# Expert FFN pipeline: where the second expert's routing mask, selection matmul and index computation sit in the hand-ordered schedule

A Trainium2 kernel in Tile, reviewed for correctness before it was run.

## The reference

~~~python
import math
import jax, jax.numpy as jnp
from jax import lax
import numpy as np
D_MODEL = 1024
BATCH = 1
SEQ = 1024
DEPTH = 1
S5_GROUP = 16
S5_WIDTH = D_MODEL // 4
S5_GROUPS = S5_WIDTH // S5_GROUP
S5_STATE = 64
S5_DT_MIN = 1e-3
S5_DT_MAX = 1e-1
LRU_WIDTH = D_MODEL // 2
LRU_BLOCK = 64
LRU_BLOCKS = LRU_WIDTH // LRU_BLOCK
LRU_CONV = 4
LRU_C = 8.0
GLA_HEADS = 4
GLA_DK = 64
GLA_DV = 64
GLA_QK = GLA_HEADS * GLA_DK
GLA_WIDTH = GLA_HEADS * GLA_DV
GLA_RANK = 16
GLA_TAU = 16.0
GLA_CHUNK = 64
N_BRANCH = 3
N_EXPERTS = 16
EXPERT_FF = 2 * D_MODEL
CAPACITY_FACTOR = 2
EPS = 1e-6
OFF_S5 = 0
OFF_LRU = OFF_S5 + S5_WIDTH
OFF_Q = OFF_LRU + LRU_WIDTH
OFF_K = OFF_Q + GLA_QK
OFF_V = OFF_K + GLA_QK
OFF_OG = OFF_V + GLA_WIDTH
OFF_ALR = OFF_OG + GLA_WIDTH
OFF_GATE = OFF_ALR + 2 * GLA_RANK
IN_WIDTH = OFF_GATE + N_BRANCH * D_MODEL
kernel_name = "hybrid_bidir_s5_rglru_gla_ec"
def rms_norm(x, g):
    x32 = x.astype(jnp.float32)
    y = x32 * lax.rsqrt(jnp.mean(x32 * x32, axis=-1, keepdims=True) + EPS)
    return (y * g.astype(jnp.float32)).astype(x.dtype)
def _lin_combine(e_i, e_j):
    a_i, b_i = e_i
    a_j, b_j = e_j
    return a_j * a_i, a_j * b_i + b_j
def _cplx_combine(e_i, e_j):
    ar_i, ai_i, br_i, bi_i = e_i
    ar_j, ai_j, br_j, bi_j = e_j
    return (ar_j * ar_i - ai_j * ai_i,
            ar_j * ai_i + ai_j * ar_i,
            ar_j * br_i - ai_j * bi_i + br_j,
            ar_j * bi_i + ai_j * br_i + bi_j)
def s5_direction(ug, lam_re, lam_im, log_dt, b_re, b_im, c_re, c_im, reverse):
    seq = ug.shape[1]
    lr = jnp.minimum(lam_re, -1e-4)
    dt = jnp.exp(log_dt)[:, None]
    mag = jnp.exp(lr * dt)
    ang = lam_im * dt
    a_re = mag * jnp.cos(ang)
    a_im = mag * jnp.sin(ang)
    den = lr * lr + lam_im * lam_im
    k_re = (((a_re - 1) * lr + a_im * lam_im) / den)[..., None]
    k_im = ((a_im * lr - (a_re - 1) * lam_im) / den)[..., None]
    bb_re = k_re * b_re - k_im * b_im
    bb_im = k_re * b_im + k_im * b_re
    bu_re = jnp.einsum('bsgh,gph->bsgp', ug, bb_re)
    bu_im = jnp.einsum('bsgh,gph->bsgp', ug, bb_im)
    shp = (1, seq) + a_re.shape
    ar = jnp.broadcast_to(a_re, shp)
    ai = jnp.broadcast_to(a_im, shp)
    _, _, x_re, x_im = lax.associative_scan(
        _cplx_combine, (ar, ai, bu_re, bu_im), reverse=reverse, axis=1)
    return (jnp.einsum('bsgp,ghp->bsgh', x_re, c_re)
            - jnp.einsum('bsgp,ghp->bsgh', x_im, c_im))
def s5_mixer(u, lam_re, lam_im, log_dt, b_re, b_im, c_re, c_im, d, w_glu):
    bsz, seq, _ = u.shape
    ug = u.reshape(bsz, seq, S5_GROUPS, S5_GROUP)
    y = d.reshape(S5_GROUPS, S5_GROUP) * ug
    for di in range(2):
        y = y + s5_direction(ug, lam_re[di], lam_im[di], log_dt[di], b_re[di], b_im[di],
                             c_re[di], c_im[di], reverse=(di == 1))
    y = y.reshape(bsz, seq, S5_WIDTH)
    z = jax.nn.gelu(y)
    return z * jax.nn.sigmoid(z @ w_glu)
def rg_lru_direction(xc, w_a, b_a, w_x, b_x, lam, reverse):
    bsz, seq, _ = xc.shape
    xr = xc.reshape(bsz, seq, LRU_BLOCKS, LRU_BLOCK)
    r = jax.nn.sigmoid(jnp.einsum('bsnc,ncd->bsnd', xr, w_a).reshape(bsz, seq, LRU_WIDTH) + b_a)
    i = jax.nn.sigmoid(jnp.einsum('bsnc,ncd->bsnd', xr, w_x).reshape(bsz, seq, LRU_WIDTH) + b_x)
    log_a = -LRU_C * r * jax.nn.softplus(-lam)
    a = jnp.exp(log_a)
    mult = jnp.sqrt(jnp.maximum(-jnp.expm1(2 * log_a), 0))
    _, h = lax.associative_scan(_lin_combine, (a, mult * (i * xc)), reverse=reverse, axis=1)
    return h
def rg_lru_mixer(xb, conv_w, conv_b, w_a, b_a, w_x, b_x, lam):
    pad = (LRU_CONV // 2, LRU_CONV - 1 - LRU_CONV // 2)
    xc = lax.conv_general_dilated(
        xb, conv_w[:, None, :], window_strides=(1,), padding=[pad],
        dimension_numbers=('NWC', 'WIO', 'NWC'), feature_group_count=LRU_WIDTH) + conv_b
    h = rg_lru_direction(xc, w_a[0], b_a[0], w_x[0], b_x[0], lam[0], reverse=False)
    return h + rg_lru_direction(xc, w_a[1], b_a[1], w_x[1], b_x[1], lam[1], reverse=True)
def gla_direction(q, k, v, g, strict):
    bsz, seq, nh, _ = q.shape
    n_chunk = seq // GLA_CHUNK
    def chunks(t):
        return t.reshape(bsz, n_chunk, GLA_CHUNK, nh, t.shape[-1]).transpose(0, 3, 1, 2, 4)
    q, k, v, g = chunks(q), chunks(k), chunks(v), chunks(g)
    bcum = jnp.cumsum(g.astype(jnp.float32), axis=3)
    b_last = bcum[:, :, :, -1:, :]
    q_dec = q * jnp.exp(bcum)
    k_dec = k * jnp.exp(-bcum)
    mask = jnp.tril(jnp.ones((GLA_CHUNK, GLA_CHUNK), dtype=bool), -1 if strict else 0)
    scores = jnp.where(mask, jnp.einsum('bhnid,bhnjd->bhnij', q_dec, k_dec), 0.0)
    o_intra = jnp.einsum('bhnij,bhnjv->bhniv', scores, v)
    chunk_kv = jnp.einsum('bhnjd,bhnjv->bhndv', k * jnp.exp(b_last - bcum), v)
    decay = jnp.exp(b_last[:, :, :, 0, :])
    def step(state, inp):
        dec, kv = inp
        return dec[..., None] * state + kv, state
    init = jnp.zeros((bsz, nh, GLA_DK, GLA_DV), chunk_kv.dtype)
    _, prev = lax.scan(step, init, (jnp.moveaxis(decay, 2, 0), jnp.moveaxis(chunk_kv, 2, 0)))
    prev = jnp.moveaxis(prev, 0, 2)
    o = o_intra + jnp.einsum('bhnid,bhndv->bhniv', q_dec, prev)
    return o.transpose(0, 2, 3, 1, 4).reshape(bsz, seq, nh, GLA_DV).astype(v.dtype)
def gla_mixer(q, k, v, og, alr, w_alpha, b_alpha, norm_g):
    bsz, seq, _ = q.shape
    shp = (bsz, seq, GLA_HEADS, GLA_DK)
    q = q.reshape(shp) * (GLA_DK ** -0.5)
    k = k.reshape(shp)
    v = v.reshape(bsz, seq, GLA_HEADS, GLA_DV)
    g_f = jax.nn.log_sigmoid(alr[..., :GLA_RANK] @ w_alpha[0] + b_alpha[0]).reshape(shp) / GLA_TAU
    g_b = jax.nn.log_sigmoid(alr[..., GLA_RANK:] @ w_alpha[1] + b_alpha[1]).reshape(shp) / GLA_TAU
    o_f = gla_direction(q, k, v, g_f, strict=False)
    fl = lambda t: jnp.flip(t, axis=1)
    o_b = fl(gla_direction(fl(q), fl(k), fl(v), fl(g_b), strict=True))
    o = rms_norm(o_f + o_b, norm_g)
    return o.reshape(bsz, seq, GLA_WIDTH) * jax.nn.silu(og)
def ec_ffn(hn, w_router, w_gate, w_up, w_down):
    bsz, seq, d = hn.shape
    cap = CAPACITY_FACTOR * seq // N_EXPERTS
    probs = jax.nn.softmax((hn @ w_router).astype(jnp.float32), axis=-1)
    gate, idx = lax.top_k(jnp.swapaxes(probs, 1, 2), cap)
    xe = jax.vmap(lambda t, i: t[i])(hn, idx)
    hid = jax.nn.silu(jnp.einsum('becd,edf->becf', xe, w_gate)) * jnp.einsum('becd,edf->becf', xe, w_up)
    ye = jnp.einsum('becf,efd->becd', hid, w_down) * gate.astype(hn.dtype)[..., None]
    return jax.vmap(lambda i, y: jnp.zeros((seq, d), y.dtype).at[i.reshape(-1)].add(y.reshape(-1, d)))(idx, ye)
def setup_inputs(seed: int = 0) -> dict:
    key = jax.random.key(seed)
    ks = iter(jax.random.split(key, 40))
    def nrm(shape, scale):
        return scale * jax.random.normal(next(ks), shape, jnp.float32)
    L = DEPTH
    G, P, H = S5_GROUPS, S5_STATE, S5_GROUP
    n = jnp.arange(P, dtype=jnp.float32)
    log_dt = jax.random.uniform(next(ks), (L, 2, G), jnp.float32,
                                math.log(S5_DT_MIN), math.log(S5_DT_MAX))
    a_c = jax.random.uniform(next(ks), (L, 2, LRU_WIDTH), jnp.float32, 0.9, 0.999)
    a = a_c ** (1.0 / LRU_C)
    return dict(
        x=nrm((BATCH, SEQ, D_MODEL), 1.0),
        mix_norm_g=1.0 + nrm((L, D_MODEL), 0.02),
        w_in=nrm((L, D_MODEL, IN_WIDTH), D_MODEL ** -0.5),
        s5_lam_re=-0.5 + nrm((L, 2, G, P), 0.01),
        s5_lam_im=math.pi * n + nrm((L, 2, G, P), 0.01),
        s5_log_dt=log_dt,
        s5_b_re=nrm((L, 2, G, P, H), (2 * H) ** -0.5),
        s5_b_im=nrm((L, 2, G, P, H), (2 * H) ** -0.5),
        s5_c_re=nrm((L, 2, G, H, P), (2 * P) ** -0.5),
        s5_c_im=nrm((L, 2, G, H, P), (2 * P) ** -0.5),
        s5_d=nrm((L, S5_WIDTH), 1.0),
        s5_w_glu=nrm((L, S5_WIDTH, S5_WIDTH), S5_WIDTH ** -0.5),
        lru_conv_w=nrm((L, LRU_CONV, LRU_WIDTH), LRU_CONV ** -0.5),
        lru_conv_b=nrm((L, LRU_WIDTH), 0.01),
        lru_w_a=nrm((L, 2, LRU_BLOCKS, LRU_BLOCK, LRU_BLOCK), LRU_BLOCK ** -0.5),
        lru_b_a=nrm((L, 2, LRU_WIDTH), 0.01),
        lru_w_x=nrm((L, 2, LRU_BLOCKS, LRU_BLOCK, LRU_BLOCK), LRU_BLOCK ** -0.5),
        lru_b_x=nrm((L, 2, LRU_WIDTH), 0.01),
        lru_lam=jnp.log(a) - jnp.log1p(-a),
        gla_w_alpha=nrm((L, 2, GLA_RANK, GLA_QK), GLA_RANK ** -0.5),
        gla_b_alpha=nrm((L, 2, GLA_QK), 0.1),
        gla_norm_g=1.0 + nrm((L, GLA_DV), 0.02),
        w_up_s5=nrm((L, S5_WIDTH, D_MODEL), S5_WIDTH ** -0.5),
        w_up_lru=nrm((L, LRU_WIDTH, D_MODEL), LRU_WIDTH ** -0.5),
        w_up_gla=nrm((L, GLA_WIDTH, D_MODEL), GLA_WIDTH ** -0.5),
        w_mix_out=nrm((L, D_MODEL, D_MODEL), D_MODEL ** -0.5),
        ffn_norm_g=1.0 + nrm((L, D_MODEL), 0.02),
        w_router=nrm((L, D_MODEL, N_EXPERTS), D_MODEL ** -0.5),
        w_exp_gate=nrm((L, N_EXPERTS, D_MODEL, EXPERT_FF), D_MODEL ** -0.5),
        w_exp_up=nrm((L, N_EXPERTS, D_MODEL, EXPERT_FF), D_MODEL ** -0.5),
        w_exp_down=nrm((L, N_EXPERTS, EXPERT_FF, D_MODEL), EXPERT_FF ** -0.5),
        final_norm_g=1.0 + nrm((D_MODEL,), 0.02),
    )
def reference(x, mix_norm_g, w_in, s5_lam_re, s5_lam_im, s5_log_dt, s5_b_re, s5_b_im,
              s5_c_re, s5_c_im, s5_d, s5_w_glu, lru_conv_w, lru_conv_b, lru_w_a, lru_b_a,
              lru_w_x, lru_b_x, lru_lam, gla_w_alpha, gla_b_alpha, gla_norm_g,
              w_up_s5, w_up_lru, w_up_gla, w_mix_out, ffn_norm_g, w_router,
              w_exp_gate, w_exp_up, w_exp_down, final_norm_g):
    bsz, seq, _ = x.shape
    h = x
    for l in range(DEPTH):
        xn = rms_norm(h, mix_norm_g[l])
        p = xn @ w_in[l]
        y_s5 = s5_mixer(p[..., OFF_S5:OFF_LRU], s5_lam_re[l], s5_lam_im[l], s5_log_dt[l],
                        s5_b_re[l], s5_b_im[l], s5_c_re[l], s5_c_im[l], s5_d[l], s5_w_glu[l])
        y_lru = rg_lru_mixer(p[..., OFF_LRU:OFF_Q], lru_conv_w[l], lru_conv_b[l], lru_w_a[l],
                             lru_b_a[l], lru_w_x[l], lru_b_x[l], lru_lam[l])
        y_gla = gla_mixer(p[..., OFF_Q:OFF_K], p[..., OFF_K:OFF_V], p[..., OFF_V:OFF_OG],
                          p[..., OFF_OG:OFF_ALR], p[..., OFF_ALR:OFF_GATE],
                          gla_w_alpha[l], gla_b_alpha[l], gla_norm_g[l])
        gates = jax.nn.sigmoid(p[..., OFF_GATE:].reshape(bsz, seq, N_BRANCH, D_MODEL))
        merged = (gates[:, :, 0] * (y_s5 @ w_up_s5[l])
                  + gates[:, :, 1] * (y_lru @ w_up_lru[l])
                  + gates[:, :, 2] * (y_gla @ w_up_gla[l]))
        h = h + merged @ w_mix_out[l]
        h = h + ec_ffn(rms_norm(h, ffn_norm_g[l]), w_router[l], w_exp_gate[l],
                       w_exp_up[l], w_exp_down[l])
    return rms_norm(h, final_norm_g)
_drawn_inputs = setup_inputs
def setup_inputs(seed=0):
    import zlib
    import numpy as np
    out = dict(_drawn_inputs(seed))
    spreads = {}
    factors = {'mix_norm_g': 3.19,
     's5_lam_re': 64.0,
     's5_lam_im': 15.378,
     's5_log_dt': 18.929,
     's5_b_re': 26.037,
     's5_b_im': 19.329,
     's5_c_re': 33.832,
     's5_c_im': 17.817,
     'lru_b_a': 41.596,
     'lru_b_x': 37.371,
     'gla_b_alpha': 3.801,
     'gla_norm_g': 7.035,
     'ffn_norm_g': 4.152,
     'final_norm_g': 8.484,
     'lru_conv_b': 3.736}
    for name, (base, spread) in spreads.items():
        noise = np.random.default_rng([zlib.crc32(name.encode()), seed]).standard_normal(out[name].shape)
        drawn = base * np.exp(spread * noise) if base else spread * noise
        out[name] = __import__('jax').numpy.asarray(drawn.astype(out[name].dtype))
    for name, factor in factors.items():
        out[name] = (out[name] * factor).astype(out[name].dtype)
    return out
~~~

## The kernel before

This version deadlocked:

~~~text
DeadlockException: Deadlock detected!
Tile tg_6610 (needed by I-6611, InstTensorTensor from kernel.py::197) is waiting for a slot of tag 'tg' (without tag= or offset=, a tile's tag is its name) of pool 'ew' (bufs=1); all of that tag's slots are held by tg_6607.
Tile xwh_6644 (needed by I-6645, InstActivation from kernel.py::45) is waiting for a slot of tag 'xwh' (without tag= or offset=, a tile's tag is its name) of pool 'ex' (bufs=6); all of that tag's slots are held by xwh_6361, xwh_6363, xwh_6574, xwh_6578, xwh_6636, xwh_6640.
Tile rawb1_6679 (needed by I-6680, InstDMACopy from kernel.py::919) is waiting for a slot of tag 'rawb1' (without tag= or offset=, a tile's tag is its name) of pool 'exb' (bufs=1); all of that tag's slots are held by rawb1_6331.
If the tiles on a line above must be live at the same time, raise bufs= for their tag or give some of them another tag.
  line 1463, in kernel: with tile.TileContext(nc) as tc:
~~~

Parts that the change does not touch are left out, as marked.

~~~python
import math
from contextlib import ExitStack
import concourse.bass as bass
import concourse.tile as tile
from concourse import mybir
from concourse._compat import with_exitstack
F32 = mybir.dt.float32
F32R = mybir.dt.float32r
BF = mybir.dt.bfloat16
I32 = mybir.dt.int32
AF = mybir.ActivationFunctionType
OP = mybir.AluOpType
PSUM = bass.MemoryType.PSUM
DRAM = bass.MemoryType.DRAM
P = 128
S = 1024
D = 1024
KT = D // P
NT = S // P
O_LRU, O_Q, O_V, O_OG, O_ALR, O_GATE = 256, 768, 1280, 1536, 1792, 1824
NE = 16
FF = 2048
EPS = 1e-6
MAGIC = 12582912.0
# ... lines 25 to 27 left out
EXP_C = [1 / 720, 1 / 120, 1 / 24, 1 / 6, 1 / 2]
# ... lines 29 to 31 left out
PI = 3.1415925
# ... lines 33 to 35 left out
def hybrid_encoder(ctx: ExitStack, tc: tile.TileContext, A, out, dbg=None):
# ... lines 37 to 39 left out
    MUL, ADD, SUB = OP.mult, OP.add, OP.subtract
# ... lines 41 to 64 left out
    consts = ctx.enter_context(tc.tile_pool(name="consts", bufs=1, side="left"))
    dpool = ctx.enter_context(tc.tile_pool(name="dscr", bufs=1, space=DRAM))
    ps1ctx = ExitStack()
    psum = ps1ctx.enter_context(tc.tile_pool(name="psum", bufs=2, space=PSUM, reuse_waits="tile"))
    def pj():
        return psum.tile([P, 2, 512], F32, name="pj", bufs=2)
    def mx():
        return psum.tile([P, 512], F32, name="mx", bufs=4)
    jp = consts.tile([P, P], I32, name="jp")
    g.iota(jp, pattern=[[1, P]], base=0, channel_multiplier=-1)
    idn = consts.tile([P, P], F32, name="idn")
    v.tensor_scalar(idn, jp, 0.0, None, op0=OP.is_equal)
    xctx, yctx, s5pctx = ExitStack(), ExitStack(), ExitStack()
    xw = xctx.enter_context(tc.tile_pool(name="xw", bufs=1, side="left", reuse_waits="tile"))
    ypool = yctx.enter_context(tc.tile_pool(name="ypool", bufs=4, side="right", reuse_waits="tile"))
    sp = s5pctx.enter_context(tc.tile_pool(name="s5p", bufs=1, side="right", reuse_waits="tile"))
    def ytile():
        return ypool.tile([P, S], F32R, name="y")
    xlctx = ExitStack()
    xload = xlctx.enter_context(tc.tile_pool(name="xload", bufs=1, side="right", reuse_waits="tile"))
    x = A["x"][0]
    X = xload.tile([P, NT, D], F32, name="X")
    def xdma(t):
        dma(X[:, t:t + 2], x[t * P:(t + 2) * P].rearrange("(t p) d -> p t d", p=P))
    def wload(src, n):
        raw = xw.tile([P, KT, P], F32, name="wraw", bufs=2)
        dma(raw[:, :n], src.rearrange("(k p) c -> p k c", p=P))
        return raw, n
    def wconv(raw, n, eng=None):
        wh = xw.tile([P, KT, P], F32R, name="wh", bufs=2)
        wl = xw.tile([P, KT, P], F32R, name="wl", bufs=2)
# ... lines 96 to 101 left out
    grow = xload.tile([KT, P], F32, name="grow")
    gmix = consts.tile([P, KT], F32, name="gmix")
    xnH = xw.tile([P, KT, S], F32R, name="xnH")
    xnL = xw.tile([P, KT, S], F32R, name="xnL")
    ss, rstd, tmp8 = (consts.tile([P, NT], F32, name=n) for n in ("ss", "rstd", "tmp8"))
    dg, first = [], []
    def sqs(t):
        for j in range(2):
            sq = xload.tile([P, D], F32, name="sq", bufs=2)
            act(sq, X[:, t + j], AF.Square, accum_out=ss[:, t + j:t + j + 1])
    def chain(t, n):
# ... lines 113 to 115 left out
        for j in range(n):
            d_ = xload.tile([P, P], F32, name="dg", bufs=NT)
# ... lines 118 to 160 left out
    rows = xload.tile([P, P], F32, name="rows")
    cols = consts.tile([P, 105], F32, name="cols")
    ldt = consts.tile([16, 2], F32, name="ldt")
# ... lines 164 to 181 left out
    B = {}
    CN = {}
    for n in ("re", "im"):
        B[n] = sp.tile([P, 16, 16], F32, name="B" + n)
        CN[n] = xload.tile([P, 4, 2, 64], F32, name="CN" + n)
# ... lines 187 to 204 left out
    def exp_acc(o, xx, shape, tag):
        a, b, c = (sp.tile(shape, F32, name=f"ea{i}") for i in range(3))
        e = sp.tile(shape, I32, name="ee")
# ... lines 208 to 221 left out
    LR, LI, DT, MAG, KRE, KIM, T0, T1 = (sp.tile(c16, F32, name=n) for n in
# ... lines 223 to 226 left out
    ldb = sp.tile([16, 2, 64], F32, name="ldb")
# ... lines 228 to 234 left out
    NL = 10
    ANG, AK, PHR, PHI, AT = (sp.tile([P, NL, 16], F32, name=n) for n in ("ANG", "AK", "PHR", "PHI", "AT"))
# ... lines 237 to 248 left out
    PWR, PWI = (sp.tile([P, 9, 16], F32, name=n) for n in ("PWR", "PWI"))
# ... lines 250 to 257 left out
    MAG8 = sp.tile(c16, F32, name="MAG8")
# ... lines 259 to 261 left out
    AM = sp.tile(c16, F32, name="AM")
    RD = sp.tile(c16, F32, name="RD")
# ... lines 264 to 283 left out
    PW = {}
    for n, src, sg in (("WR", PWR, 1), ("WI", PWI, 1), ("CR", PWR, 1), ("CI", PWI, 1), ("CN", PWI, -1)):
        t = sp.tile([P, 16, 8], F32, name="pq" + n)
# ... lines 287 to 293 left out
    HIR, HII = (sp.tile([P, 16, 8], F32, name=n) for n in ("HIR", "HII"))
    LOR, LOI = (sp.tile([P, 16, 16], F32, name=n) for n in ("LOR", "LOI"))
    t0 = sp.tile([P, 16, 8], F32, name="rt0")
    t1 = sp.tile([P, 16, 8], F32, name="rt1")
# ... lines 298 to 307 left out
    BB = {}
    for n in ("re", "im"):
        BB[n] = sp.tile([P, 16, 16], F32, name="BB" + n)
    kr = KRE[:, :, None].to_broadcast([P, 16, 16])
    ki = KIM[:, :, None].to_broadcast([P, 16, 16])
    t2, t3 = (sp.tile([P, 16, 16], F32, name=n) for n in ("rt2", "rt3"))
    cmul(g, BB["re"], BB["im"], B["re"], B["im"], kr, ki, t2, t3)
    CT, CB = {}, {}
    for n, sg in (("re", 1.0), ("im", -1.0)):
# ... lines 317 to 319 left out
        CT[n] = sp.tile([P, 16, 16], F32, name="CT" + n)
        CB[n] = sp.tile([P, 16, 32], F32, name="CB" + n)
# ... lines 322 to 347 left out
    def evac(ps, dst, n=P):
        with tc.high_priority():
            ev = xw.tile([P, S], F32, name="ev", bufs=2)
            act(ev[:n], ps.rearrange("p a b -> p (a b)")[:n], AF.Copy)
            dma(dst, ev[:n])
    UD = dpool.tile([256, 8, P], F32, name="UD")
    KD = dpool.tile([16, 16, 15, 16], F32, name="KD")
    ZD = dpool.tile([256, 8, P], F32, name="ZD")
    GD = dpool.tile([1056, S], F32, name="GD")
    VD = dpool.tile([S, 256], F32, name="VD")
    vactx = ExitStack()
    vap = vactx.enter_context(tc.tile_pool(name="vap", bufs=1, side="left", reuse_waits="tile"))
    def col_va():
        C = 288
        wv = []
        al = ytile().bitcast(F32)[:, 0:256].rearrange("p (t c) -> p t c", t=NT)
        with tc.high_priority():
            for k in range(0, KT, 2):
                raw = xw.tile([P, KT, P], F32, name="wraw", bufs=2).rearrange("p k c -> p (k c)")
# ... lines 367 to 369 left out
                wh = vap.tile([P, 2, C], F32R, name="wvh", bufs=4)
                if k < 4:
                    wl = ytile()[:, 0:2 * C].rearrange("p (k c) -> p k c", k=2)
                else:
                    wl = vap.tile([P, 2, C], F32R, name="wvl", bufs=2)
                split(wh, wl, raw)
                wv.append((wh, wl))
        for h in range(NT // 2):
# ... lines 378 to 383 left out
            with tc.high_priority():
                ev = xw.tile([P, S], F32, name="ev", bufs=2)[:, 0:512].rearrange("p (t c) -> p t c", t=2)
# ... lines 386 to 388 left out
        ev = xw.tile([P, S], F32, name="ev", bufs=2)
# ... lines 390 to 397 left out
    def gate(branch, j, pool=None):
        ps = proj(O_GATE + branch * D + j * P)
        with tc.high_priority():
            G = pool.tile([P, S], F32, name="G") if pool else xw.tile([P, S], F32, name="ev", bufs=2)
            G = G.rearrange("p (a b) -> p a b", a=2)
            act(G, ps, AF.Tanh, scale=0.5)
        return G
    def early_gate(j):
        if not early:
            early[-1] = pgctx.enter_context(tc.tile_pool(name="pgp", bufs=2, side="left", reuse_waits="tile"))
        early[j] = gate(0, j, early[-1])
    LD = dpool.tile([512, S], F32, name="LD")
    def col_s5(j):
        ps = proj(j * P)
        with tc.high_priority():
            ev = xw.tile([P, S], F32, name="ev", bufs=2)
# ... lines 414 to 430 left out
    sw = s5ctx.enter_context(tc.tile_pool(name="s5w", bufs=1, side="right", reuse_waits="tile"))
    U = sw.tile([P, 16, P], F32, name="U")
    for q in range(8):
        dma(U[q * 16:(q + 1) * 16], dram(UD, q * P, [[1024, 16], [16384, 16], [1, P]]))
    Z = sw.tile([P, 16, P], F32, name="Z")
    wg = sw.tile([P, 2, 256], F32, name="wg")
# ... lines 437 to 439 left out
    def prep(b, o):
        cs = slice(4 * b, 4 * b + 4)
        ta = sw.tile(c4, F32, name="ta")
        tb = sw.tile(c4, F32, name="tb")
        for n in ("Wre", "Wim", "Cre", "Cim"):
            o[n] = sw.tile(c4, F32, name=n)
        for n in ("Rre", "Rim"):
            o[n] = sw.tile(c4f, F32, name=n)
# ... lines 448 to 451 left out
        tc_ = sw.tile(c4, F32, name="va")
        td = sw.tile(c4, F32, name="vb")
# ... lines 454 to 463 left out
    def s5_batch(b, o):
        f4 = lambda z: z.rearrange("p c s h -> p c (s h)")
        WT = {}
        for n in ("re", "im"):
# ... lines 468 to 470 left out
            WT[n] = sw.tile(c4f, F32, name="WT" + n)
# ... lines 472 to 487 left out
        kms = sw.tile([P, 2, 4, 16], F32, name="kms")
        k0s = sw.tile([16, 4, 16], F32, name="k0s")
# ... lines 490 to 502 left out
        TO = sw.tile([P, 4, P], F32, name="TO")
# ... lines 504 to 506 left out
        SP = {}
# ... lines 508 to 515 left out
        Vr, Vi, ta, tb = (sw.tile(c4f, F32, name=n) for n in ("Vr", "Vi", "va", "vb"))
# ... lines 517 to 529 left out
        XS = {}
        for n, x0, x1, op in (("re", Vr, Vi, SUB), ("im", Vi, Vr, ADD)):
            XS[n] = sw.tile([P, 4, P + 1], F32, name="XS" + n)
# ... lines 533 to 538 left out
        Y = [mx(), mx()]
# ... lines 540 to 555 left out
    def s5_gen():
# ... lines 557 to 564 left out
        zT = sw.tile([P, 2, S], F32, name="Z")
        dma(zT, ZD.rearrange("(k p) t n -> p k (t n)", p=P))
        yield
        TT = sw.tile([P, 2, S], F32, name="U")
        for m in range(2):
            T = TT[:, m]
# ... lines 571 to 590 left out
    yp2 = mctx.enter_context(tc.tile_pool(name="yp2", bufs=4, side="right", reuse_waits="tile"))
    mp = mctx.enter_context(tc.tile_pool(name="mp", bufs=1, side="right", reuse_waits="tile"))
    merged = mp.tile([P, KT, S], F32, name="merged")
# ... lines 594 to 601 left out
    def s5_out(j):
        G = early[j] if j in early else gate(0, j)
# ... lines 604 to 608 left out
    pg2 = pg2ctx.enter_context(tc.tile_pool(name="pg2", bufs=1, side="left", reuse_waits="tile"))
    glctx = ExitStack()
    gw = glctx.enter_context(tc.tile_pool(name="gw", bufs=1, side="right", reuse_waits="tile"))
    NCH = 16
    mkF = gw.tile([P, P], I32, name="mkF")
    mkB = gw.tile([P, P], I32, name="mkB")
# ... lines 615 to 618 left out
    m64 = gw.tile([P, 512], BF, name="m64")
    v.memset(m64, 1.0)
    v.memset(m64[:, 0:512:64], 0.0)
    nba = gw.tile([P, 4], F32, name="nba")
    v.tensor_scalar(nba, gba, -1.0, None, op0=MUL)
    sc = gw.tile([P, 2, 2, P], F32, name="sc")
    g.memset(sc, 0.0)
    def gt(name="gt", dt=F32, shape=(P, S)):
        return gw.tile(list(shape), dt, name="gt", bufs=6)
    def gin(j, ct):
        t = gw.tile([P, S], F32, name="gin", bufs=2)
# ... lines 630 to 632 left out
    def gla_gen():
        for ct in range(2):
# ... lines 635 to 639 left out
            wal = gw.tile([16, 2, P], F32, name="wal")
            dma(wal, A["gla_w_alpha"][0, :, :, ct * P:(ct + 1) * P].rearrange("d r c -> r d c"))
            for d in range(2):
# ... lines 643 to 645 left out
                for h in range(2):
                    hs = slice(h * 512, h * 512 + 512)
                    ps = mx()
                    alr = gw.tile([16, 512], F32, name="alr", bufs=1)
# ... lines 650 to 663 left out
                dc = gw.tile([P, NCH], F32, name="dc", bufs=2)
                act(dc, T1[:, 0:S:64] if d else T1[:, 63:S:64], AF.Copy)
                QD = qT if d else gt()
                stt(QD, qT, 0.125, T1, MUL, MUL)
                act(T1, T2, AF.Exp, scale=1.0 / 16)
                KD_ = kT if d else T1
# ... lines 670 to 674 left out
                for h in range(2):
                    kN = gw.tile([P, 4, P], F32, name="kN")
# ... lines 677 to 698 left out
            O = [mx(), mx()]
# ... lines 700 to 731 left out
            rs = gw.tile([P, 2, NT], F32, name="rs", bufs=2)
            r2 = gw.tile([P, 2, NT], F32, name="r2", bufs=2)
            r3 = gw.tile([P, 2, NT], F32, name="r3", bufs=2)
# ... lines 735 to 755 left out
            yh, yl = (yp2.tile([P, S], F32R, name="y") for _ in range(2))
# ... lines 757 to 760 left out
    def gla_out(j):
        G = early[KT + j] if j < 3 else gate(2, j)
# ... lines 763 to 770 left out
    pg3 = pg3ctx.enter_context(tc.tile_pool(name="pg3", bufs=1, side="left", reuse_waits="tile"))
    lrctx = ExitStack()
    lw = lrctx.enter_context(tc.tile_pool(name="lw", bufs=1, side="right", reuse_waits="tile"))
    WGr = lw.tile([P, 4, P], F32, name="lwg")
    g.memset(WGr, 0.0)
    sm = [P, 8]
    l0, l1, l2, l3 = (lw.tile(sm, F32, name=f"l{i}") for i in range(4))
    hba, hbx, hc = (lw.tile(sm, F32, name=n) for n in ("hba", "hbx", "hc"))
# ... lines 779 to 796 left out
    def lru_conv(c):
# ... lines 798 to 801 left out
        WGh = lw.tile([P, 4, P], F32R, name="lwh")
        WGl = lw.tile([P, 4, P], F32R, name="lwl")
        xp = lw.tile([P, S + 3], F32R, name="xcl").bitcast(F32)
# ... lines 805 to 807 left out
        xc = lw.tile([P, S], F32, name="xc")
# ... lines 809 to 815 left out
        xh = lw.tile([P, S], F32R, name="xch")
        xl = lw.tile([P, S + 3], F32R, name="xcl")[:, 0:S]
# ... lines 818 to 820 left out
    def lru_gen():
        for c in range(4):
# ... lines 823 to 825 left out
            for d in range(2):
                q = slice(4 * d + c, 4 * d + c + 1)
                yield
                rr_ = lw.tile([P, S], F32, name="lr", bufs=2)
                ii_ = lw.tile([P, S], F32, name="li", bufs=1)
# ... lines 831 to 837 left out
                th = lw.tile([P, S], F32, name="lt", bufs=1)
                act(th, rr_, AF.Tanh, bias=nhc[:, q], scale=nhc[:, q])
                act(rr_, rr_, AF.Exp, bias=hc[:, q], scale=hc[:, q])
                s2 = lw.tile([P, S], F32, name="ls", bufs=1)
# ... lines 842 to 855 left out
            else:
                yh, yl = (yp2.tile([P, S], F32R, name="y") for _ in range(2))
# ... lines 858 to 860 left out
    NA = 4
# ... lines 862 to 870 left out
    def load_wmix(pool, h):
        wh = pool.tile([P, KT, 512], F32R, name="wmh")
        wl = pool.tile([P, KT, 512], F32R, name="wml")
        for k in range(0, KT, 2):
            raw = pool.tile([P, 2, 512], F32, name="wmr", bufs=2)
# ... lines 876 to 879 left out
    class wmr:
        def tile(self, *_, **k):
            return w0p.tile([P, 2, 512], F32, name="wmr", bufs=2).rearrange("p a b -> p (a b)")
    for j in range(KT):
        G = early[2 * KT + j] if j < NA else gate(1, j, wmr() if j == KT - 1 else None)
        U_ = up(A["w_up_lru"][0], ylru, j)
        if j < KT - 1:
            gated(G, U_, j, False)
        if j == 2:
# ... lines 889 to 891 left out
            w0p = w0ctx.enter_context(tc.tile_pool(name="w0p", bufs=1, side="right", reuse_waits="tile"))
# ... lines 893 to 895 left out
    c2 = c2ctx.enter_context(tc.tile_pool(name="c2", bufs=1, side="left", reuse_waits="tile"))
    WE = [A["w_exp_gate"][0], A["w_exp_up"][0], A["w_exp_down"][0]]
    SEQ = []
# ... lines 899 to 903 left out
    NX = len(SEQ)
    raws = {}
    XB, NB = 6, 11
    ring = ["c0", "a0", "a1"] + [f"b{i}" for i in range(8)] + ["a2", "a3"] + [f"b{i}" for i in range(8, NB)]
    RING = len(ring)
    exa = exb = None
    ecctx = ExitStack()
    exc = ecctx.enter_context(tc.tile_pool(name="exc", bufs=1, side="left", reuse_waits="tile"))
    def slot(name):
        return {"a": exa, "b": exb, "c": exc}[name[0]].tile([P, 2048], F32, name="raw" + name)
# ... lines 914 to 925 left out
    pp_ = pctx.enter_context(tc.tile_pool(name="pp", bufs=1, side="left", reuse_waits="tile"))
    MH, ML = [], []
    for t in range(NT):
        MH.append(pp_.tile([P, KT, P], F32R, name=f"MH{t}"))
        ML.append(pp_.tile([P, KT, P], F32R, name=f"ML{t}"))
    H0 = pp_.tile([P, NT, 512], F32, name="H0")
# ... lines 932 to 938 left out
    with tc.high_priority():
        G, U_ = (z.rearrange("p a b -> p (a b)") for z in (G, U_))
# ... lines 941 to 949 left out
    psm = psmctx.enter_context(tc.tile_pool(name="psm", bufs=2, space=PSUM, reuse_waits="tile"))
    def bank(name, bufs=2):
        return psm.tile([P, 512], F32, name=name, bufs=bufs)
    for t in range(2, NT):
        msplit(t)
    HACC = dpool.tile([S, D], F32, name="HACC")
    HN = dpool.tile([S, D], F32, name="HN")
    wr = c2.tile([P, KT, NE], F32, name="wr")
    dma(wr, A["w_router"][0].rearrange("(k p) e -> p k e", p=P))
    gfo = c2.tile([P, KT], F32, name="gfo")
# ... lines 960 to 962 left out
    probs = c2.tile([P, NT, NE], F32, name="probs")
    ssq = c2.tile([P, 2, NT], F32, name="ssq")
    LG = psm.tile([P, NT, NE], F32, name="LG", bufs=1)
    v.memset(LG, 0.0)
    PT = psm.tile([P, 2, 512], F32, name="PT", bufs=1)
# ... lines 968 to 970 left out
    def logits(t, h, H, pool):
# ... lines 972 to 974 left out
        hT = pool.tile([P, 4, P], F32, name="hT", bufs=2)
# ... lines 976 to 981 left out
    def residual(t, h, H, ps, pool):
        tt(v, H(t), ps, H(t), ADD)
        g.dma_start(HACC[t * P:(t + 1) * P, h * 512:(h + 1) * 512], H(t))
        sq = pool.tile([P, 512], F32, name="sq")
# ... lines 986 to 1000 left out
    pj8 = c2.tile([P, 1], I32, name="pj8")
    g.iota(pj8, pattern=[[0, 1]], base=0, channel_multiplier=1)
    pf = c2.tile([P, 1], F32, name="pf")
    v.tensor_copy(pf, pj8)
    v.tensor_scalar(pj8, pj8, 7, None, op0=OP.bitwise_and)
    jf = c2.tile([P, 1], F32, name="jf")
    v.tensor_copy(jf, pj8)
    SH = list(range(27, -1, -3))
    jsh = c2.tile([P, len(SH)], I32, name="jsh")
    for i, sh in enumerate(SH):
        v.tensor_scalar(jsh[:, i:i + 1], jf, float(2 ** sh), None, op0=MUL)
    blk = c2.tile([P, P], BF, name="blk")
    bi_ = c2.tile([P, P], I32, name="bi")
    g.iota(bi_, pattern=[[1, P]], base=0, channel_multiplier=0)
    v.tensor_scalar(bi_, bi_, 3, None, op0=OP.logical_shift_right)
    b8 = c2.tile([P, 1], I32, name="b8")
    g.iota(b8, pattern=[[0, 1]], base=0, channel_multiplier=1)
    v.tensor_scalar(b8, b8, 3, None, op0=OP.logical_shift_right)
    b8f = c2.tile([P, 1], F32, name="b8f")
    v.tensor_copy(b8f, b8)
    v.tensor_scalar(blk, bi_, b8f, None, op0=OP.is_equal)
    tri = c2.tile([P, P], BF, name="tri")
    v.tensor_scalar(tri, jp, 0.0, None, op0=OP.is_gt)
    ones = c2.tile([P, P], BF, name="ones")
    v.memset(ones, 1.0)
    islot = c2.tile([P, P], F32, name="islot")
    g.iota(islot, pattern=[[1, P]], base=0, channel_multiplier=0, allow_small_or_imprecise_dtypes=True)
    aux = c2.tile([P, NE, NT, 8], BF, name="aux")
# ... lines 1029 to 1031 left out
    cur = c2.tile([P, 1], I32, name="cur")
    cand = c2.tile([P, 1], I32, name="cand")
# ... lines 1034 to 1039 left out
    exa = eactx.enter_context(tc.tile_pool(name="exa", bufs=1, side="right", reuse_waits="tile"))
    w1ctx = ExitStack()
    wmp = w1ctx.enter_context(tc.tile_pool(name="wmp", bufs=1, side="right", reuse_waits="tile"))
    w1p = w1ctx.enter_context(tc.tile_pool(name="w1p", bufs=1, side="right", reuse_waits="tile"))
    wmh = wmp.tile([P, KT, 512], F32R, name="wmh")
    wml = wmp.tile([P, KT, 512], F32R, name="wml")
# ... lines 1046 to 1054 left out
    gff = w1p.tile([P, D], F32, name="gff")
# ... lines 1056 to 1059 left out
    rs_, hrs = (c2.tile([P, NT], F32, name=n) for n in ("rs_", "hrs"))
    h1 = lambda t: H1[t // 4][:, t % 4]
    hns = {}
    def keep(t, h):
        if not h:
            hns[t] = w1p.tile([P, 2, 512], F32, name="hn", bufs=3)
# ... lines 1066 to 1068 left out
    def norm(c):
        ss_, tm2 = (w1p.tile([P, 4], F32, name=z) for z in ("ss2", "tm2"))
# ... lines 1071 to 1074 left out
    def soft(c):
        n = c.stop - c.start
        wide = [P, n, NE]
        nm, sm_ = (w1p.tile([P, n], F32, name=z) for z in ("nm", "sm"))
        e0, e1, e2 = (w1p.tile(wide, F32, name=f"e{i}") for i in range(3))
        ei = w1p.tile(wide, I32, name="ei")
# ... lines 1081 to 1098 left out
        prr = w1p.tile([P, n, NE, 8], F32, name="prr")
# ... lines 1100 to 1104 left out
    def parts(c, pool):
        n = c.stop - c.start
        wide = [P, NE, n]
        rem = pool.tile(wide, F32, name="rem")
        rem8 = pool.tile([P, n], F32, name="rem8")
# ... lines 1110 to 1116 left out
    cnt0 = c2.tile([P, 1], F32, name="cnt0")
    junk0 = w1p.tile([P, 512], BF, name="junk0")
    with tc.manual_schedule():
        lgen = iter(())
        for t in range(NT):
# ... lines 1122 to 1135 left out
            if t == 5:
                for fn in parts(slice(0, 4), w1p):
                    fn()
            if t == 6:
                v.tensor_scalar(junk0, PT[:, 0], cand.bitcast(F32), 0.0, op0=OP.is_ge, op1=ADD, accum_out=cnt0)
        norm(slice(4, NT))
        for _ in lgen:
            pass
        spread(slice(4, NT), soft(slice(4, NT)))
    tap("probs", probs)
    pctx.close()
    ebctx = ExitStack()
    exb = ebctx.enter_context(tc.tile_pool(name="exb", bufs=1, side="left", reuse_waits="tile"))
    for r in range(3, 11):
        load(r)
    w1ctx.close()
    exctx = ExitStack()
    ex = exctx.enter_context(tc.tile_pool(name="ex", bufs=1, side="right", reuse_waits="tile"))
    def xhigh(i, q):
        raw = raws[2 * i + q // 2][:, (q % 2) * 1024:(q % 2) * 1024 + 1024]
        if q % 2:
            raws.pop(2 * i + q // 2)
        wh = ex.tile([P, 1024], F32R, name="xwh", bufs=XB)
        act(wh, raw, AF.Copy)
        return raw, wh
    def xlow(raw, wh):
        wl = ex.tile([P, 1024], F32R, name="xwl", bufs=XB)
        tt(v, wl, raw, wh.bitcast(F32), SUB)
        return wh, wl
    def xsplit(i, q):
        return xlow(*xhigh(i, q))
    tkctx = ExitStack()
    tk = tkctx.enter_context(tc.tile_pool(name="tk", bufs=1, side="right", reuse_waits="tile"))
    early_w = [xhigh(n // 4, n % 4) for n in range(XB)]
    dig = tk.tile(c1, I32, name="dig", bufs=2)
    cnt = tk.tile(c1, F32, name="cnt")
    prd = tk.tile(c1, BF, name="prd")
    junk = tk.tile([P, 2, 512], BF, name="junk")
    sl = c2.tile([P, NT, NE], F32, name="sl")
    sl2 = tk.tile([P, NT, NE], F32, name="sl2")
    cgs = tk.tile([P, NE], F32, name="cgs")
    G2 = tk.tile([P, NT, 2, NE], BF, name="G2")
    late = parts(slice(4, NT), tk)
    with tc.manual_schedule():
        for i, sh in enumerate(SH):
            half_ = slice(1 if i == 0 else 0, 2)
            v.tensor_scalar(junk[:, half_], PT[:, half_], cand.bitcast(F32), 0.0, op0=OP.is_ge, op1=ADD, accum_out=cnt)
            if i == 0:
                v.tensor_scalar(prd, cnt, cnt0, 128.0, op0=ADD, op1=OP.is_ge)
            else:
                v.tensor_scalar(prd, cnt, 128.0, None, op0=OP.is_ge)
            ps = bank("mo")
            te.matmul(ps[:, 0:1], blk, prd, start=True, stop=True)
            if i:
                tt(v, cur, cur, dig, OP.bitwise_or)
                dig = tk.tile(c1, I32, name="dig", bufs=2)
            for fn in late[2 * i:2 * i + 2]:
                fn()
            v.tensor_scalar(dig, ps[:, 0:1], -1.0, float(2 ** sh), op0=ADD, op1=MUL)
            if i + 1 < len(SH):
                stt(cand, dig, cur, jsh[:, i + 1:i + 2], OP.bitwise_or, OP.bitwise_or)
        tt(v, cur, cur, dig, OP.bitwise_or)
        thr = bank("pt")
        te.transpose(thr[:, 0:P], cur.bitcast(F32).to_broadcast([P, P]), idn)
        thb = thr[:, 0:P].rearrange("p (e j) -> p e j", j=8)[:, None, :, 0].to_broadcast([P, NT, NE])
        tt(v, G2[:, :, 0], probs, thb, OP.is_gt)
        tt(v, G2[:, :, 1], probs, thb, OP.is_equal)
        cg = bank("mo")
        for t in range(NT):
            te.matmul(cg[:, 0:NE], ones, G2[:, t, 0], start=(t == 0), stop=(t == NT - 1))
        pos = bank("pt")
        fl = lambda z: z.rearrange("p t g e -> p (t g e)")
        te.matmul(pos[:, 0:256], tri, fl(G2), start=True, stop=False)
        for t in range(NT - 1):
            te.matmul(pos[:, (t + 1) * 32:256], ones, G2[:, t:t + 1].to_broadcast([P, NT - 1 - t, 2, NE]), start=False,
                      stop=(t == NT - 2))
        pv = pos[:, 0:256].rearrange("p (t g e) -> p t g e", t=NT, g=2)
        BIG = 4096.0
        v.tensor_scalar(cgs, cg[:, 0:NE], -BIG, None, op0=ADD)
        stt(sl, pv[:, :, 0], -BIG, G2[:, :, 0], ADD, MUL)
        tt(v, sl2, pv[:, :, 1], cgs[:, None, :].to_broadcast([P, NT, NE]), ADD)
        tt(v, sl2, sl2, G2[:, :, 1])
        stt(sl, sl, BIG, sl2, ADD, ADD)
    tap("slots", sl)
    tkctx.close()
    e2ctx = ExitStack()
    ew = e2ctx.enter_context(tc.tile_pool(name="ew", bufs=1, side="right", reuse_waits="tile"))
    psmctx.close()
    ps2ctx = ExitStack()
    ps2 = ps2ctx.enter_context(tc.tile_pool(name="ps2", bufs=2, space=PSUM, reuse_waits="tile"))
    def bk(name, bufs):
        return ps2.tile([P, 512], F32, name=name, bufs=bufs)
    class Ex:
        pass
    def sel_mask(e):
        E = Ex()
        E.e, E.hT, E.xp = e, {}, {}
        E.oh = ew.tile([P, 512], F32, name="tg", bufs=1).bitcast(BF).rearrange("p (t c) -> p t c", t=NT)
        tt(v, E.oh, islot[:, None, :].to_broadcast([P, NT, P]), sl[:, :, e, None].to_broadcast([P, NT, P]),
           OP.is_equal)
        return E
    def sel_mm(E):
        E.ps = bk("se", 1)
        for t in range(NT):
            te.matmul(E.ps[:, 0:8], E.oh[:, t], aux[:, E.e, t], start=(t == 0), stop=(t == NT - 1))
    def sel_idx(E):
        ax = ew.tile([P, 2], F32, name="ax", bufs=2)
        v.tensor_copy(ax, E.ps[:, 0:2])
        E.idx = ew.tile([P, 1], I32, name="idx", bufs=4)
        stt(E.idx, ax[:, 0:1], 128.0, ax[:, 1:2], MUL, ADD)
    def sel_gate(E):
        fac = ew.tile([P, 3], F32, name="fac", bufs=4)
        v.tensor_reduce(fac[:, 0:2], E.ps[:, 2:8].rearrange("p (a b) -> p a b", b=3), axis=mybir.AxisListType.X, op=ADD)
        stt(fac[:, 2:3], fac[:, 1:2], 2.0, fac[:, 1:2], MUL, MUL)
        E.gate, E.hrs, E.rsq = (fac[:, i:i + 1] for i in range(3))
    def gather(E):
        E.xe = ew.tile([P, D], F32, name="xe", bufs=1)
        g.indirect_dma_start(out=E.xe, out_offset=None, in_=HN,
                             in_offset=bass.IndirectOffsetOnAxis(ap=E.idx[:, :1], axis=0))
    def tpose(src):
        ps = bk("tp", 2)
        for j in range(4):
            te.transpose(ps[:, j * P:(j + 1) * P], src[:, j * P:(j + 1) * P], idn)
        return ps
    def x_pose(E, h):
        E.xp[h] = tpose(E.xe[:, h * 512:(h + 1) * 512])
    def x_split(E, h):
        if h == 0:
            E.xh = ew.tile([P, KT, P], F32R, name="xeh", bufs=1)
            E.xl = ew.tile([P, KT, P], F32R, name="xel", bufs=1)
        hs = slice(4 * h, 4 * h + 4)
        split(E.xh[:, hs].rearrange("p a b -> p (a b)"), E.xl[:, hs].rearrange("p a b -> p (a b)"), E.xp[h])
    def gu(E, w):
        ps = bk("gu", 3)
        for k in range(KT):
            wh, wl = w[k // 2]
            c = slice((k % 2) * 512, (k % 2) * 512 + 512)
            mm3(ps, E.xh[:, k], E.xl[:, k], wh[:, c], wl[:, c], k == 0, k == KT - 1)
        return ps
    def glu1(E):
        E.tg = ew.tile([P, 512], F32, name="tg", bufs=1)
        act(E.tg, E.pg, AF.Tanh, scale=E.hrs)
        stt(E.tg, E.tg, 1.0, E.pg, ADD, MUL)
    def glu2(E):
        E.hid = ew.tile([P, 512], F32, name="hid", bufs=1)
        stt(E.hid, E.tg, E.rsq, E.pu, MUL, MUL)
    def h_split(E, f):
        hh = ew.tile([P, 4, P], F32R, name="hTh", bufs=1)
        hl = ew.tile([P, 4, P], F32R, name="hTl", bufs=1)
        split(hh.rearrange("p a b -> p (a b)"), hl.rearrange("p a b -> p (a b)"), E.hp)
        E.hT[f] = (hh, hl)
    def down(E, f, w):
        if f == 0:
            E.py = ps2.tile([P, 2, 512], F32, name="py", bufs=1)
        hh, hl = E.hT[f]
        for j in range(4):
            wh, wl = w[j]
            for p_, (a, b) in enumerate(((hh, wl), (hh, wh), (hl, wh))):
                for h in range(2):
                    te.matmul(E.py[:, h], a[:, j], b[:, h * 512:(h + 1) * 512],
                              start=(f == 0 and j == 0 and p_ == 0), stop=(f == 3 and j == 3 and p_ == 2))
    def weigh(E):
        E.yo = ew.tile([P, D], F32, name="yo", bufs=1)
        act(E.yo.rearrange("p (a b) -> p a b", a=2), E.py, AF.Copy, scale=E.gate)
    def scatter(E):
        g.indirect_dma_start(out=HACC, out_offset=bass.IndirectOffsetOnAxis(ap=E.idx[:, :1], axis=0),
                             in_=E.yo, in_offset=None, compute_op=ADD)
    def hid_pose(E):
        E.hp = tpose(E.hid)
    EX = {}
    with tc.manual_schedule():
        EX[0] = sel_mask(0)
        sel_mm(EX[0])
        sel_idx(EX[0])
        gather(EX[0])
        sel_gate(EX[0])
        W = {0: [xlow(*z) for z in early_w[:3]]}
    pre, post = {}, {}
    def at(d, i, f, *a):
        d.setdefault(i, []).append(lambda: f(*a))
    def begin(e):
        EX[e] = sel_mask(e)
    for i, (op, e, f) in enumerate(SEQ):
        E_ = lambda fn, e=e, *a: (lambda: fn(EX[e], *a))
        nx = lambda fn, e=e, *a: (lambda: fn(EX[e + 1], *a))
        if op == "g":
            at(pre, i + 1, E_(glu1))
        if op == "u":
            at(pre, i + 1, E_(glu2))
            at(post, i + 1, E_(hid_pose))
            at(pre, i + 2, E_(h_split, e, f))
        if op == "d" and f == 3 and e < NE - 1:
            at(pre, i + 1, E_(weigh))
            at(pre, i + 2, E_(scatter))
        if e < NE - 2 and (op, f) == ("d", 0):
            at(pre, i, begin, e + 2)
            at(post, i, E_(sel_mm, e + 2))
            at(pre, i + 2, E_(sel_idx, e + 2))
            at(pre, i + 2, E_(sel_gate, e + 2))
        if e < NE - 1:
            if (op, f) == ("u", 0):
                if e == 0:
                    at(pre, i, begin, 1)
                    for fn in (sel_mm, sel_idx, sel_gate):
                        at(pre, i, nx(fn))
                at(pre, i, nx(gather))
            if (op, f) == ("g", 3):
                at(post, i, nx(x_pose, e, 0))
            if (op, f) == ("u", 3):
                at(post, i, nx(x_pose, e, 1))
                at(pre, i + 1, nx(x_split, e, 0))
                at(pre, i + 1, nx(x_split, e, 1))
    rows_ = HACC.rearrange("(t p) d -> p t d", p=P)
    FIN = NX - 8
    B_ = {}
    fs, fr, ft = (c2.tile([P, NT + 1], F32, name=n) for n in ("fs", "fr", "ft"))
    rsq = c2.tile([P, 2], F32, name="rsq")
    def fin_load(j):
        B_[j] = slot(ring[(2 * FIN + j) % RING]).rearrange("p (t d) -> p t d", t=2)
        dma(B_[j], rows_[:, 2 * j:2 * j + 2])
    def fin_gain(h):
        ps = bk("se", 1)
        for j in range(4):
            te.transpose(ps[:, j * P:(j + 1) * P], gfo[:, 4 * h + j:4 * h + j + 1].to_broadcast([P, P]), idn)
        B_[f"g{h}"] = ps
    def fin_room():
        raw = slot(ring[(2 * FIN + 4) % RING])
        B_["g"], B_["j"] = raw[:, 0:D], raw[:, D:2 * D]
    def fin_gain2(h):
        act(B_["g"][:, h * 512:h * 512 + 512], B_[f"g{h}"], AF.Copy)
    def base_rows(E):
        E.yo = ew.tile([P, D], F32, name="yo", bufs=1)
        g.indirect_dma_start(out=E.yo, out_offset=None, in_=HACC,
                             in_offset=bass.IndirectOffsetOnAxis(ap=E.idx[:, :1], axis=0))
    def fin_rs(c):
        v.tensor_scalar(fs[:, c], fs[:, c], 1.0 / D, EPS, op0=MUL, op1=ADD)
        rsqrt(fr[:, c], fs[:, c], ft[:, c])
    def fin_sq(t):
        act(B_["j"], B_[t // 2][:, t % 2], AF.Square, accum_out=fs[:, t:t + 1])
    def fin_out(t):
        b_ = B_[t // 2][:, t % 2]
        stt(b_, b_, fr[:, t:t + 1], B_["g"], MUL, MUL)
        dma(out[0, t * P:(t + 1) * P], b_)
    def row_add(E):
        for h in range(2):
            hs = slice(h * 512, h * 512 + 512)
            stt(E.yo[:, hs], E.py[:, h], E.gate, E.yo[:, hs], MUL, ADD)
            act(B_["j"][:, hs], E.yo[:, hs], AF.Square, accum_out=rsq[:, h:h + 1])
    def row_out(E):
        tt(v, fs[:, NT:NT + 1], rsq[:, 0:1], rsq[:, 1:2], ADD)
        fin_rs(slice(NT, NT + 1))
        stt(E.yo, E.yo, fr[:, NT:NT + 1], B_["g"], MUL, MUL)
        g.indirect_dma_start(out=out.rearrange("b s d -> (b s) d"),
                             out_offset=bass.IndirectOffsetOnAxis(ap=E.idx[:, :1], axis=0), in_=E.yo, in_offset=None)
    at(pre, NX - 3, lambda: base_rows(EX[NE - 1]))
    for j in range(4):
        at(post, FIN + j // 2, fin_load, j)
    at(post, FIN + 2, fin_room)
    for h in range(2):
        at(post, FIN + 2 + 2 * h, fin_gain, h)
        at(pre, FIN + 4 + 2 * h, fin_gain2, h)
    for t in range(NT):
        at(post, NX - 6 + t // 2, fin_sq, t)
    at(pre, NX - 2, fin_rs, slice(0, NT))
    at(pre, NX - 2, fin_out, 0)
    for t in (1, 2):
        at(post, NX - 1, fin_out, t)
    at(post, NX - 1, lambda: row_add(EX[NE - 1]))
    for t in range(3, NT):
        at(post, NX - 1, fin_out, t)
    at(post, NX - 1, lambda: row_out(EX[NE - 1]))
    with tc.manual_schedule():
        for r in range(11, RING):
            load(r)
        for h in range(2):
            x_pose(EX[0], h)
            x_split(EX[0], h)
        W[0].append(xlow(*early_w[3]))
        W[1] = [xlow(*z) for z in early_w[4:]]
        for i, (op, e, f) in enumerate(SEQ):
            for fn in pre.pop(i, ()):
                fn()
            if 2 * i + RING < 2 * NX:
                load(2 * i + RING)
            if 2 * i + 1 + RING < 2 * NX:
                load(2 * i + 1 + RING)
            if i + 1 < NX:
                w = W.setdefault(i + 1, [])
                while len(w) < (4 if i + 2 < NX else 2):
                    w.append(xsplit(i + 1, len(w)))
            w = W.pop(i)
            while len(w) < 4:
                w.append(xsplit(i, len(w)))
            E = EX[e]
            if op == "g":
                E.pg = gu(E, w)
            elif op == "u":
                E.pu = gu(E, w)
            else:
                down(E, f, w)
            for fn in post.pop(i, ()):
                fn()
    e2ctx.close()
    exctx.close()
    eactx.close()
    ebctx.close()
    ecctx.close()
    ps2ctx.close()
    c2ctx.close()
_INS = ['x', 'mix_norm_g', 'w_in', 's5_lam_re', 's5_lam_im', 's5_log_dt', 's5_b_re', 's5_b_im',
        's5_c_re', 's5_c_im', 's5_d', 's5_w_glu', 'lru_conv_w', 'lru_conv_b', 'lru_w_a', 'lru_b_a',
        'lru_w_x', 'lru_b_x', 'lru_lam', 'gla_w_alpha', 'gla_b_alpha', 'gla_norm_g', 'w_up_s5',
        'w_up_lru', 'w_up_gla', 'w_mix_out', 'ffn_norm_g', 'w_router', 'w_exp_gate', 'w_exp_up',
        'w_exp_down', 'final_norm_g']
_OUTS = [((1, S, D), 'float32')]
def kernel(**inputs):
    import numpy as _np
    import concourse.bacc as _bacc
    from concourse.bass_utils import run_bass_kernel_spmd as _run
    nc = _bacc.Bacc("TRN2", target_bir_lowering=False, num_devices=1)
    arrays, aps = {}, {}
    for name in _INS:
        a = _np.ascontiguousarray(inputs[name])
        arrays[f"in_{name}_dram"] = a
        aps[name] = nc.dram_tensor(f"in_{name}_dram", a.shape, mybir.dt.from_np(a.dtype), kind="ExternalInput").ap()
    outs = [nc.dram_tensor(f"out_{i}_dram", shape, mybir.dt.from_np(_np.dtype(dt)), kind="ExternalOutput").ap()
            for i, (shape, dt) in enumerate(_OUTS)]
    with tile.TileContext(nc) as tc:
        hybrid_encoder(tc, aps, outs[0])
    r = _run(nc, [arrays], core_ids=[0])
    return r.results[0]["out_0_dram"]
~~~

## The change

The expert phase runs under a manual schedule in which each step's gate, up or down matmuls are surrounded by `pre` and `post` helper lists. The selection mask of an expert shares the single-buffered `tg` tile with the GLU intermediate. The change builds expert 1's mask before step 0, runs its selection matmul after step 0's gate matmuls, and leaves the index, gate factors and gather at step 1. The mask has then been consumed before expert 0's first `glu1` takes the `tg` slot.

~~~diff
--- before.py
+++ after.py
@@ -1334,11 +1334,12 @@
             at(pre, i + 2, E_(sel_gate, e + 2))
         if e < NE - 1:
             if (op, f) == ("u", 0):
                 if e == 0:
-                    at(pre, i, begin, 1)
-                    for fn in (sel_mm, sel_idx, sel_gate):
-                        at(pre, i, nx(fn))
+                    at(pre, 0, begin, 1)
+                    at(post, 0, nx(sel_mm))
+                    at(pre, i, nx(sel_idx))
+                    at(pre, i, nx(sel_gate))
                 at(pre, i, nx(gather))
             if (op, f) == ("g", 3):
                 at(post, i, nx(x_pose, e, 0))
             if (op, f) == ("u", 3):
~~~

## The check

The check is the build for the chip, then a run in the instruction-level simulator with its race detector on. The run must end, and the outputs must be finite and agree with the reference within bounds. The ways it can end:

A. it passes
B. a data race: two accesses to the same memory (SBUF, PSUM or DRAM) that nothing orders, a PSUM bank conflict among them
C. a semaphore race: a wait that different increments can meet, or an increment or clear that is not ordered with a wait and can change what the wait sees
D. deadlock or hang: instructions wait on each other for ever, whether the build finds the cycle, the simulator stops, or the run times out
E. NaN or inf turns up in an output or on the way
F. wrong values: finite, but they differ from the reference by more than the check allows
G. a read of memory that was never written or still holds another tile's data, or an access out of bounds
H. the build refuses the kernel: no space, an operand or instruction that the hardware rules do not allow, or a check of the builder such as low-precision accumulation
I. the chip stops the program with an error

## The review, before the run

**The `tg` slot (`bufs=1`), the riskiest place.**
- In the old order `pre[1]` held `glu1(EX[0])` and then `begin(1)`. `glu1` filled `tg`, whose last reader is `glu2` in `pre[2]`. The mask write therefore waited on a Vector instruction behind it in the same queue.
- The reported `xwh` and `rawb1` waits follow from that. `xwh_6644` needs step 1's `gu`, which sat behind `sel_mm(1)` on the PE. `rawb1` needs `xlow` calls that were queued behind the mask on Vector.
- In the new order, mask 0 is read by `sel_mm(EX[0])` in the earlier block, so its slot is free for `at(pre, 0, begin, 1)`.
- Mask 1 is read by `at(post, 0, nx(sel_mm))`, behind step 0's `gu` on the PE.
- `glu1(EX[0])` in `pre[1]` waits for that matmul. The matmul waits only for the mask on Vector and for earlier PE work, so there is no cycle.

**Later `tg` users.**
- The `SEQ` lines are not shown. `h_split` at `i + 2` with single-buffered `hTh` fits g0 u0 g1 u1 d0 g2 u2 d1 g3 u3 d2 for expert 0, with its d3 later, 12 steps per expert and NX = 192.
- At d0 (step 4), `pre[4]` holds `glu2` of u1, appended at i=3, and then `begin(e + 2)`. `sel_mm` is in `post[4]`. The next `glu1` is in `pre[6]`, so the lifetimes are disjoint.
- An order with d0 between g1 and u1 would deadlock again. With d2 likewise between g3 and u3, it would also leave `E.hT[3]` unset for the last expert.

**List mechanics.** Both lists are filled before the main loop pops them, so adding to index 0 while processing i=1 works. `EX[1]` exists before `post[0]`. `pre[1]` becomes `glu1`, `sel_idx`, `sel_gate`, `gather`, so the index precedes the gather.

**PSUM.**
- `se` 1 + `tp` 2 + `gu` 3 + `py` 2 = 8 banks.
- `EX[0].ps` in `se` is read by `sel_idx` and `sel_gate` before `sel_mm(1)`. `EX[1].ps` is read in `pre[1]`, before `sel_mm(2)` in `post[4]`.
- `fin_gain` takes `se` long after the last selection.
- `sel_mm` starts its own group with `start=(t == 0)`, in a bank that no open group shares.

**Weight ring.**
- `xwh` has 6 slots. At step i, two of the four new tiles reuse slots freed by `gu(i-1)` and two wait for early matmuls of `gu(i)`.
- Those matmuls need only tiles already split, so ACT waiting on the PE is not circular.
- RING is 16. `load(2 * i + RING)` replaces raw 2i, which was split at step i-1 or in `early_w`.

**Other buffers.**
- `xe`: `gather(1)` follows both `x_pose(EX[0], h)` calls, so its one slot comes free.
- `idx` and `fac`: at most three experts are live, against `bufs=4`.
- `tp`: the two `x_pose` results are consumed in `pre[10]`, before `hid_pose` in `post[10]`.
- `yo`: `scatter` at step 14 precedes the next `weigh`. `base_rows` at step 189 follows the scatter of expert 14 at 182.

**Tail.** FIN = 184 and 2·184 + 16 = 384 = 2·NX, so no load follows. `fin_load` takes ring slots 0 to 3 and `fin_room` slot 4, after their raws are split. HACC reads follow scatters of the same DRAM tile. The write least visible here is `row_out`, which must land after every `fin_out`.

**Space.** The raws take 128 KiB, the split weights 48 and the large `ew` tiles 24, 200 KiB in all. The visible small tiles add about 7.9 KiB. The Trainium skill's SBUF page leaves about 208 KiB usable. This is tight, but no tile is added or grown.

**Shapes and numerics.** The mask is 512 fp32 viewed as 1024 bf16, which is NT × 128, as for every other expert. Only the time of computation moves; the operands are the same.

Least trust goes to `tg` shared by mask and GLU, because it depends on the hidden `SEQ`. Next are late stages that the earlier build never scheduled.

A 80%, B 4%, C 1%, D 6%, E 1%, F 4%, G 1%, H 3%, I 0%.

Forecast: A.

## The result

The version passed the check.

## Why

**The `tg` slot (`bufs=1`).** The earlier run decides this place.
- In that version `pre[1]` got `glu1(EX[0])` first, appended at i=0, and then `begin(1)`, appended at i=1. `glu1` creates a `tg` tile and makes two writes, `act(E.tg, E.pg, ...)` and the `stt`. Next comes the mask's `tg` tile and its `tt`.
- The report fits this count. The holder is `tg_6607`, two numbers are left for the two writes, and the waiter is `tg_6610`, needed by I-6611, an InstTensorTensor.
- In code order the holder (`glu1`) is first, the waiter (the mask) second, and the holder's last reader, the `stt` in `glu2` in `pre[2]`, third. The mask and `glu2` both run on Vector, and the manual schedule keeps their order. The mask waited for a release that stood behind it.

**Why the new order closes it.** The order is now mask 1 in `pre[0]`, `sel_mm(EX[1])` in `post[0]`, `glu1(EX[0])` in `pre[1]`.
- Mask 1 takes the slot from mask 0, whose last reader is `sel_mm(EX[0])` in the earlier block.
- `glu1` takes it after `te.matmul(E.ps[:, 0:8], E.oh[:, t], ...)` of expert 1. That matmul needs mask 1, the `se` bank and earlier PE work. None of these needs `glu1` or anything queued after it.

**The other two lines of the report.** Both follow from the stuck mask.
- Step 1 asks for four `xwh` tiles for step 2, and two slots were free after step 0's `gu`. That fits the held `xwh_6636` and `xwh_6640` and the waiting `xwh_6644`. The third tile needs step 1's `gu`, which stood behind `sel_mm(EX[1])` on the PE.
- `rawb1` is ring index 4. With RING = 16 its next load is r = 20, at i = 2. Raw 4 is read by the step-2 splits made at step 1, and their `xlow` stood behind the mask on Vector.
- The fix therefore needed no more `xwh` or raw slots, and it adds none.

**The `se` bank (`bk("se", 1)`).** `sel_idx(EX[0])` and `sel_gate(EX[0])` read expert 0's sums before the main loop. Expert 1's sums are read in `pre[1]`, and the next `sel_mm` is in `post[4]` on the inferred `SEQ`. No second group opens while the bank is still needed.

**Names and indices.** `post[0]` looks up `EX[1]`, which `begin` sets in `pre[0]`. `sel_idx` is appended before `gather`, so `E.idx` exists when `gather` uses it.

**Small slips (the first was not run).**
- `begin` left at `pre[1]` with `sel_mm` in `post[0]` would raise a KeyError on `EX[1]`.
- `begin` and `sel_mm` both kept after `glu1` in `pre[1]` is the version that deadlocked.

**Later experts.** They keep `begin` in the step of `d0`, where `glu2` was appended earlier, and `sel_mm` after that step's `down`. The passing run covers them, and also the tail, which the earlier version did not reach.

**Not settled.** The order in `SEQ` is inferred from the helper offsets and the report. Nothing shows whether other placements also work, such as `sel_mm` in `pre[1]` with the mask in `pre[0]`. Nothing shows what the new order costs in time.

## On a chip

The DMA page of the Trainium skill says that another DMA's write that lands between an accumulating DMA's read and its write of the same bytes is lost, so on a chip the scatters into `HACC` rest on the completion waits that Tile places between them. The simulator's race detector raised no complaint there, but no chip run is shown.

## The review in hindsight

The forecast was right. The deciding step was to follow one slot in code order: "`glu1(EX[0])` in `pre[1]` waits for that matmul. The matmul waits only for the mask on Vector and for earlier PE work, so there is no cycle."

The review first explained the old deadlock with the same method. It saw that the mask waited on a Vector instruction behind it, and that the `xwh` and `rawb1` waits were consequences. That showed that moving the mask could clear all three lines without more buffers.

The quoted sentence leaves out one wait of the matmul: the single `se` bank, which needs `sel_idx(EX[0])` and `sel_gate(EX[0])` on Vector first. The PSUM part of the review supplies it, so the conclusion stands. Trying another order of `SEQ` against the helper offsets was sound work, since the later experts share the same slot.

## What to carry to other kernels

When two kinds of tile share a tag with one buffer under a manual schedule, write down each tile's first write and last read in code order, with the engine of each. If the last reader of the holder stands behind the first write of the waiter on the same in-order engine, the build deadlocks, whatever the data dependences say. In a report with several waiting tiles, look for the one wait that explains the rest before raising any `bufs`. Here, moving one mask and its matmul cleared all three lines without enlarging a buffer.
